# A change to a kernel

A Trainium2 kernel in Tile for eight cores. Each change is traced through the code before it is run; then its result is given, and at the end why.

## The inputs

From the reference program:

~~~python
D_MODEL = 1024
BATCH = 1
SEQ = 1024
DEPTH = 1
CONV_DIM = D_MODEL
CONV_KERNEL = 31
POOL_DIM = D_MODEL
POOL_WINDOWS = (2, 4, 8, 16)
N_POOL_GROUPS = len(POOL_WINDOWS)
POOL_GROUP_DIM = POOL_DIM // N_POOL_GROUPS
POOL_OUT_GROUP_DIM = D_MODEL // N_POOL_GROUPS
D_FF = 2816
FFN_KERNEL = 3
IN_COLS = 2 * CONV_DIM + POOL_DIM + 2 * D_MODEL
EPS = 1e-6
kernel_name = "hybrid_gated_conformer_pool_block"
_drawn_inputs = setup_float32
def setup_float32(seed: int = 0) -> dict:
    key = jax.random.key(0)
    ks = jax.random.split(key, 20)
    f32 = jnp.float32
    nrm = lambda k, shape: jax.random.normal(k, shape, f32)
    L, D = DEPTH, D_MODEL
    return {
        "x": nrm(ks[0], (BATCH, SEQ, D)),
        "w_in": nrm(ks[1], (L, D, IN_COLS)) * D ** -0.5,
        "b_in": nrm(ks[2], (L, IN_COLS)) * 0.02,
        "conv_dw_w": nrm(ks[3], (L, CONV_KERNEL, CONV_DIM)) * CONV_KERNEL ** -0.5,
        "conv_dw_b": nrm(ks[4], (L, CONV_DIM)) * 0.02,
        "conv_ln_g": 1.0 + 0.05 * nrm(ks[5], (L, CONV_DIM)),
        "conv_ln_b": 0.02 * nrm(ks[6], (L, CONV_DIM)),
        "conv_w_out": nrm(ks[7], (L, CONV_DIM, D)) * CONV_DIM ** -0.5,
        "pool_w": nrm(ks[8], (L, N_POOL_GROUPS, POOL_GROUP_DIM, POOL_OUT_GROUP_DIM)) * POOL_GROUP_DIM ** -0.5,
        "pool_scale": 1.0 + 0.05 * nrm(ks[9], (L, D)),
        "mix_w_out": nrm(ks[10], (L, D, D)) * D ** -0.5,
        "norm_mix": 1.0 + 0.05 * nrm(ks[11], (L, D)),
        "ffn_w_up": nrm(ks[12], (L, D, 2 * D_FF)) * D ** -0.5,
        "ffn_dw_w": nrm(ks[13], (L, FFN_KERNEL, 2 * D_FF)) * FFN_KERNEL ** -0.5,
        "ffn_dw_b": nrm(ks[14], (L, 2 * D_FF)) * 0.02,
        "ffn_w_down": nrm(ks[15], (L, D_FF, D)) * D_FF ** -0.5,
        "norm_ffn": 1.0 + 0.05 * nrm(ks[16], (L, D)),
        "norm_final": 1.0 + 0.05 * nrm(ks[17], (D,)),
    }
def setup_float32(seed=0):
    import zlib
    import numpy as np
    out = dict(_drawn_inputs(seed))
    spreads = {}
    factors = {'b_in': 6.445,
     'conv_dw_b': 4.413,
     'conv_ln_g': 2.858,
     'conv_ln_b': 8.0,
     'ffn_dw_b': 4.066,
     'pool_scale': 3.492,
     'norm_ffn': 2.711}
    for name, (base, spread) in spreads.items():
        noise = np.random.default_rng([zlib.crc32(name.encode()), seed]).standard_normal(out[name].shape)
        drawn = base * np.exp(spread * noise) if base else spread * noise
        out[name] = __import__('jax').numpy.asarray(drawn.astype(out[name].dtype))
    for name, factor in factors.items():
        out[name] = (out[name] * factor).astype(out[name].dtype)
    return out
def setup_inputs():
    return {k: jnp.asarray(v).astype(jnp.bfloat16) for k, v in setup_float32(0).items()}
~~~

## The kernel

This version passes the check below. Parts that the changes do not touch are left out, as marked.

~~~python
import concourse.bass as bass
from concourse import mybir
from concourse.libnrt import CoreAddress, get_dma_mask_from_physical, logical_to_physical_core_id
BF = mybir.dt.bfloat16
F32 = mybir.dt.float32
ACT = mybir.ActivationFunctionType
ALU = mybir.AluOpType
ENG = mybir.EngineType
GROUPS = [list(range(8))]
EPS = 1e-6
T = 1024
D = 1024
KW = 31
NS = 36
FM = 256
FX = 384
F0X = 2048
XS = 640
F = 2816
KG = [(0,), (1,), (2, 3), (4, 5), (6, 7)]
XG = [[(0, 4), (1, 5), (2, 6, 3, 7)], [(0, 4, 1, 5), (2, 6, 3, 7)]]
XI = [{k: (g, ks.index(k)) for g, ks in enumerate(gs) for k in ks} for gs in XG]
XK = [0, 4, 1, 5, 2, 6, 3, 7]
KI = {k: (g, ks.index(k)) for g, ks in enumerate(KG) for k in ks}
MESH = ("core_a", "core_b", "hbm")
def input_shard_spec():
    return {
        "conv_dw_w": (None, None, MESH),
        "conv_dw_b": (None, MESH),
    }
def kernel(tc, ins, outs):
    with (
        tc.sbuf_pool(name="sb", bufs=1) as sb,
        tc.sbuf_pool(name="wk", bufs=2) as wk,
        tc.manual_schedule(),
    ):
        steps = _body(tc, tc.nc, ins, outs[0], sb, wk)
        next(steps)
        with tc.psum_pool(name="ps", bufs=8) as psp:
            steps.send((psp, None))
        with tc.psum_pool(name="pacc", bufs=1) as pacc, tc.psum_pool(name="ps2", bufs=5) as psp:
            try:
                steps.send((psp, pacc))
            except StopIteration:
                pass
def _body(tc, nc, ins, out, sb, wk):
    psp, pacc = yield
    def bank(shape, name, dt=F32):
        return psp.tile(shape, dt, tag="ps", name=name)
    epsx = sb.tile([128, 2], F32, name="epsx")
    nc.vector.memset(epsx[:, 0:1], D * EPS)
    nc.vector.memset(epsx[:, 1:2], EPS)
    dum = sb.tile([128, 8], F32, name="dum")
    def preload(func, col, src=None):
        src = epsx[:, 0:1] if src is None else src
        p = src.shape[0]
        nc.scalar.activation(dum[0:p, col:col + 1], src, func, scale=0.0, bias=epsx[0:p, 0:1])
    xo = sb.tile([128, D], BF, name="xo")
    for arm in tc.SwitchCoreId([ENG.SP], n=128):
        rank = arm.logical % 8
        for a, b in ((0, XS), (XS, D)):
            nc.sync.dma_start(out=xo[:, a:b], in_=ins["x"][0, 128 * rank:128 * rank + 128, a:b])
    va0 = sb.tile([8, 128], BF, name="va0")
    nc.scalar.dma_start(out=va0[:], in_=ins["norm_mix"][0].rearrange("(k p) -> k p", p=128))
    cw = sb.tile([KW, 128], BF, name="cw")
    nc.scalar.dma_start(out=cw[:], in_=ins["conv_dw_w"][0])
    preload(ACT.Sqrt, 0)
    wz = sb.tile([128, 512], BF, name="wz")
    nc.vector.memset(wz[:], 0.0)
    def keep_warm(n, name):
        pw = bank([128, 512], name)
        for _ in range(n):
            nc.tensor.matmul(pw[:], lhsT=wz[:, 0:128], rhs=wz[:], start=True, stop=True)
    keep_warm(7, "ps_k0")
    pid_s = nc.sync.partition_id()
    par_s = pid_s % 2
    w_in = ins["w_in"][0].rearrange("(k p) n -> p k n", p=128)
    w_own = [sb.tile([128, 8, 128], BF, name=f"wown{j}") for j in range(3)]
    def load_w(j):
        nc.sync.dma_start(out=w_own[j][:], in_=w_in[:, :, bass.ds(pid_s * 128 + j * 1024, 128)])
    load_w(1)
    load_w(0)
    va1 = sb.tile([6, 128], BF, name="va1")
    b3 = ins["b_in"][0, 0:3072].rearrange("(j r p) -> j r p", r=8, p=128)
    b2 = ins["b_in"][0, 3072:5120].rearrange("(r j p) -> r j p", r=8, p=128)
    nc.sync.dma_start(out=va1[0:3, :], in_=b3[:, bass.ds(pid_s, 1), :].rearrange("j o p -> (j o) p"))
    nc.sync.dma_start(out=va1[3:5, :], in_=b2[bass.ds(pid_s, 1), :, :].rearrange("o j p -> (o j) p"))
    nc.sync.dma_start(out=va1[5:6, :], in_=ins["conv_dw_b"][:])
    ident = sb.tile([128, 128], BF, name="ident")
    nc.gpsimd.memset(ident[:], 0.0)
    nc.gpsimd.affine_select(
# ... lines 92 to 94 left out
    ident32 = sb.tile([128, 128], BF, name="ident32")
    nc.vector.tensor_scalar_mul(ident32[:], ident[:], 32.0)
    hT = [sb.tile([128, 8, len(ks), 128], BF, name=f"hT{g}", tag=f"hT{g}") for g, ks in enumerate(KG)]
    u_ph = sb.tile([128, 4, 256], BF, name="u_ph", tag="u_ph")
    u4 = sb.tile([128, 4, 264], BF, name="u4")
    nc.gpsimd.memset(u4[:, :, 0:8], 0.0)
    snd_p = sb.tile([128, 8, 2, 80], BF, name="snd_p")
    snd_u = sb.tile([128, 8, 128], BF, name="snd_u")
    snd_g = sb.tile([128, 8, 2, 128], BF, name="snd_g", tag="go1")
    rcv_p = sb.tile([128, 8, 2, 80], BF, name="rcv_p")
    rcv_u = sb.tile([128, 8, 128], BF, name="rcv_u")
    rcv_g = sb.tile([128, 8, 2, 128], BF, name="rcv_g", tag="pa1")
    nc.gpsimd.memset(snd_p[:, 0, 0, 0:16], 0.0)
    et = sb.tile([128, 4, NS, 32], BF, name="et", tag="et")
    va_t = sb.tile([128, 8], F32, name="va_t")
    va_b = sb.tile([128, 6], F32, name="va_b")
    def to_columns(dst, src, n):
        pt = bank([128, 64], "ps_t", BF)
        nc.tensor.transpose(pt[:, 0:n], src[0:n, :], ident[0:n, 0:n])
        nc.vector.tensor_copy(dst[:, 0:n], pt[:, 0:n])
    def norm_send(cc, src, ssum, rest, gcol, hs, dst, sems, nm, after=lambda: None):
        sr = sb.tile([128, 2], F32, name=f"sr{nm}")
        nc.scalar.activation(sr[:, 0:1], ssum, ACT.Sqrt, bias=rest)
        after()
        nc.vector.reciprocal(sr[:, 1:2], sr[:, 0:1])
        dt = sb.tile([128, 128], BF, name=f"diag{nm}")
        nc.vector.tensor_scalar_mul(dt[:], ident32[:], sr[:, 1:2])
        pss = []
        for ks in KG:
            ps = bank([128, 2, 128], "ps_x")
            for i, k in enumerate(ks):
                nc.tensor.matmul(
                    ps[:, i, :], lhsT=src[:, 128 * k:128 * k + 128], rhs=dt[:], start=True, stop=True
                )
            pss.append(ps)
        for g, ks in enumerate(KG):
            for i, k in enumerate(ks):
                if g % 2 == 0:
                    nc.vector.tensor_scalar_mul(hs[g][:, i, :], pss[g][:, i, :], gcol(k))
                else:
                    nc.scalar.activation(hs[g][:, i, :], pss[g][:, i, :], ACT.Copy, scale=gcol(k))
            cc.remote_dma_broadcast_einops(
                dst[g][:], hs[g][:], remote_sem=sems[g], repeat="R p k t -> S p R k t"
            )
        for g in range(len(KG)):
            cc.wait_inc(sems[g], 16, acquire=[dst[g][:]])
    def rhs_h(k, h):
        return hT[KI[k][0]][:, 4 * h:4 * h + 4, KI[k][1], :]
    def proj(lhs, h, name):
        ps = bank([128, 512], name)
        for k in range(8):
            nc.tensor.matmul(ps[:], lhsT=lhs(k), rhs=rhs_h(k, h), start=(k == 0), stop=(k == 7))
        return ps
    def uout(h, pg, pv):
        sg = wk.tile([128, 512], BF, name="sg", tag="sg")
        nc.scalar.activation(sg[:], pg[:], ACT.Sigmoid, bias=va_b[:, 1:2])
        nc.vector.scalar_tensor_tensor(
            out=u_ph[:, :, 128 * h:128 * h + 128].rearrange("p q m -> p m q"),
            in0=pv[:].rearrange("p (m q) -> p m q", q=4), scalar=va_b[:, 0:1],
            in1=sg[:].rearrange("p (m q) -> p m q", q=4), op0=ALU.add, op1=ALU.mult,
        )
    cwr = sb.tile([KW, 4, 4, 32], BF, name="cwr")
    rev = sb.tile([KW, 39], BF, name="rev")
# ... lines 158 to 162 left out
    mk = sb.tile([128, 32], BF, name="mk")
# ... lines 164 to 166 left out
    def build_taps():
        ps = bank([128, 4, 39], "ps_w")
        for g in range(4):
            nc.tensor.matmul(
                ps[:, g, :], lhsT=cwr[:, g, :, :].rearrange("k q c -> k (q c)"), rhs=rev[:],
                start=True, stop=True,
            )
        wt = sb.tile([128, 4, NS], F32, name="wt")
        for q in range(4):
            sl = slice(32 * q, 32 * q + 32)
            nc.vector.tensor_copy(wt[sl, :, :], ps[sl, :, 3 - q:39 - q])
        for g in range(4):
            nc.gpsimd.tensor_tensor(
                et[:, g, :, :], mk[:].unsqueeze(1).to_broadcast([128, NS, 32]),
                wt[:, g, :].unsqueeze(2).to_broadcast([128, NS, 32]), ALU.mult,
            )
    def shuffle_in(h):
        ps = bank([128, 4, 128], "ps_si")
        for g in range(4):
            for q in range(4):
                nc.tensor.matmul(
                    ps[32 * q:32 * q + 32, g, :], lhsT=ident[:, 32 * g:32 * g + 32],
                    rhs=u_ph[:, q, 128 * h:128 * h + 128], start=True, stop=True, skip_group_check=True,
                )
        nc.vector.tensor_copy(u4[:, 0:2, 8 + 128 * h:136 + 128 * h], ps[:, 0:2, :])
        nc.scalar.copy(u4[:, 2:4, 8 + 128 * h:136 + 128 * h], ps[:, 2:4, :])
    def conv(h):
        ps = bank([128, 4, 128], "ps_c")
        for g in range(4):
            for j in range(9):
                nc.tensor.matmul(
                    ps[:, g, :], lhsT=et[:, g, 4 * j:4 * j + 4, :].rearrange("p s c -> p (s c)"),
                    rhs=u4[:, g, 8 + 128 * h - j:136 + 128 * h - j], start=(j == 0), stop=(j == 8),
                )
        y4 = wk.tile([128, 4, 128], BF, name="y4", tag="y4")
        nc.vector.tensor_copy(y4[:, 0:2, :], ps[:, 0:2, :])
        nc.scalar.copy(y4[:, 2:4, :], ps[:, 2:4, :])
        return y4
    def shuffle_out(h, y4):
        ps = bank([128, 4, 128], "ps_so")
# ... lines 207 to 214 left out
        if h == 0:
            nc.vector.tensor_scalar_add(dst, src, va_b[:, 5:6])
        else:
            nc.scalar.activation(dst, src, ACT.Identity, bias=va_b[:, 5:6])
    sums = []
    sumt = sb.tile([128, 3200], F32, name="sumt", tag="sumt")
    rcv_pf = rcv_p[:].rearrange("p r x t -> p (r x) t")
    def pool_sum(g):
        prev = sums[g - 1] if g else rcv_pf
        sh = 1 << g
        n = 16 - 4 * g
        lo = 2 * sh - 1
        o = (0, 1280, 2240, 2880)[g]
        cur = sumt[:, o:o + n * 80].rearrange("p (n t) -> p n t", n=n)
        off = 0 if g == 0 else 4
        nc.gpsimd.tensor_tensor(
            cur[:, :, lo:80], prev[:, off:off + n, lo:80], prev[:, off:off + n, lo - sh:80 - sh], ALU.add
        )
        sums.append(cur)
    def pool_fix():
        for g in range(4):
            nc.gpsimd.tensor_tensor(
                sums[g][:, 0:3:2, 16:32], sums[g][:, 0:3:2, 16:32],
                cor[:, g, :].unsqueeze(1).to_broadcast([128, 2, 16]), ALU.mult
            )
    def pool_out(g):
        nc.vector.scalar_tensor_tensor(
            out=pooled[:, 2 * g:2 * g + 2, :].rearrange("p r (x t) -> p (r x) t", x=2),
            in0=sums[g][:, 0:4, 16:80], scalar=1.0 / (2 << g),
            in1=rcv_pf[:, 4 * g:4 * g + 4, 16:80], op0=ALU.mult, op1=ALU.subtract,
        )
    with tc.collective(
        replica_groups=GROUPS, shared_outs=[t[:] for t in hT] + [rcv_p[:], rcv_u[:], rcv_g[:]], sems=8
    ) as cc:
        to_columns(va_t, va0, 8)
        ss = sb.tile([128, 4], F32, name="ss")
        junk = wk.tile([128, D], BF, name="junk", tag="junk")
        nc.scalar.activation(junk[:, 0:XS], xo[:, 0:XS], ACT.Square, accum_out=ss[:, 0:1])
        nc.vector.scalar_tensor_tensor(
            out=junk[:, XS:D], in0=xo[:, XS:D], scalar=1.0, in1=xo[:, XS:D], op0=ALU.mult, op1=ALU.mult,
            accum_out=ss[:, 1:2],
        )
        nc.vector.tensor_scalar_add(ss[:, 2:3], ss[:, 1:2], D * EPS)
        hs0 = [sb.tile([128, len(ks), 128], BF, name=f"hsa{g}", tag=f"hs{g}") for g, ks in enumerate(KG)]
        norm_send(cc, xo, ss[:, 0:1], ss[:, 2:3], lambda k: va_t[:, k:k + 1], hs0, hT, cc.sems[0:5], "a")
        preload(ACT.Sigmoid, 1, hs0[3][:, 1, 0:1])
        identf = sb.tile([128, 128], F32, name="identf")
        nc.vector.tensor_copy(identf[:], ident[:])
        pairf = sb.tile([128, 128], F32, name="pairf")
        for i in range(2):
            nc.vector.tensor_tensor(pairf[:, 64 * i:64 * i + 64], identf[:, 0:64], identf[:, 64:128], ALU.add)
        onesm = sb.tile([128, 128], BF, name="onesm")
        nc.vector.memset(onesm[:], 1.0 / 1024.0)
        onesf = sb.tile([128, 128], F32, name="onesf")
        nc.vector.memset(onesf[:], 1.0)
        nhalf = sb.tile([128, 2], F32, name="nhalf")
        nc.vector.memset(nhalf[:], -0.5)
        corr = sb.tile([128, 8, 4, 16], F32, name="corr")
        io = sb.tile([128, 16], F32, name="io")
# ... lines 274 to 280 left out
        cor = sb.tile([128, 4, 16], F32, name="cor")
        nc.vector.tensor_copy(cor[:], corr[:, bass.ds(pid_v, 1), :, :].rearrange("p o g t -> p (o g) t"))
        hm4 = sb.tile([128, 4], F32, name="hm4")
        nc.vector.memset(hm4[:], 1.0)
        nc.vector.memset(hm4[:, 0:1], 0.0)
        hm = sb.tile([128, 2], F32, name="hm")
        nc.vector.tensor_copy(hm[:, 0:1], hm4[:, bass.ds(pid_v // 2, 1)])
        nc.vector.tensor_scalar(hm[:, 1:2], hm[:, 0:1], -1.0, 1.0, op0=ALU.mult, op1=ALU.add)
        nc.vector.tensor_copy(
            cwr[:], cw[:].rearrange("k (g c) -> k g c", g=4).unsqueeze(2).to_broadcast([KW, 4, 4, 32])
        )
        keep_warm(3, "ps_k1")
        pgv = [[bank([128, 512], "ps_gv") for h in range(2)] for j in range(2)]
        for k in range(8):
            for j in (1, 0):
                for h in range(2):
                    nc.tensor.matmul(
                        pgv[j][h][:], lhsT=w_own[j][:, k, :], rhs=rhs_h(k, h), start=(k == 0), stop=(k == 7)
                    )
            if k == 2:
                to_columns(va_b, va1, 6)
                build_taps()
        vb = sb.tile([24, 128], BF, name="vb")
        w_gab = sb.tile([128, 8, 256], BF, name="w_gab", tag="go0")
        w_p = sb.tile([128, 4, 2, 256], BF, name="w_p", tag="pa0")
        ps_b = sb.tile([128, D], BF, name="ps_b")
        w_u = sb.tile([128, 8, 2, FM], BF, name="w_u")
        vf = sb.tile([4, 2, FM + FX], BF, name="vf")
        gfr = sb.tile([128, 512], BF, name="gfr")
        xe = sb.tile([128, 2, 512], BF, name="xe")
        nc.vector.tensor_copy(w_own[2][0:1, 0, 0:1], hT[4][0:1, 7, 1, 0:1])
        load_w(2)
        nc.sync.dma_start(out=w_gab[:], in_=w_in[:, :, bass.ds(pid_s * 256 + 3072, 256)])
        for i, n in enumerate(("conv_ln_g", "conv_ln_b", "norm_ffn")):
            nc.sync.dma_start(out=vb[8 * i:8 * i + 8, :], in_=ins[n][0].rearrange("(k p) -> k p", p=128))
        def load_full(t, name, parts, which):
            v = ins[name][0].rearrange("(k p) n -> p k n", p=128)
            n = 8 // parts
            for h in which:
                nc.sync.dma_start(out=t[:, n * h:n * h + n, :], in_=v[:, n * h:n * h + n, :])
        nc.sync.dma_start(out=w_p[:], in_=ins["pool_w"][0].rearrange("g (k p) n -> p g k n", p=128))
        nc.sync.dma_start(out=ps_b[:], in_=ins["pool_scale"][0:1, :].to_broadcast([128, D]))
        w_o = sb.tile([128, 8, D], BF, name="w_o", tag="w_o")
        load_full(w_o, "conv_w_out", 4, range(4))
        w_m = sb.tile([128, 8, D], BF, name="w_m", tag="w_m")
        for j in range(2):
            for c0, cols in ((0, bass.ds(pid_s * FM + F * j, FM)), (FM, bass.ds(par_s * FX + F0X + F * j, FX))):
                n = FX if c0 else FM
                nc.sync.dma_start(out=vf[0:3, j, c0:c0 + n], in_=ins["ffn_dw_w"][0, :, cols])
                nc.sync.dma_start(out=vf[3:4, j, c0:c0 + n], in_=ins["ffn_dw_b"][:, cols])
        for e in range(2):
            nc.sync.dma_start(
                out=gfr[64 * e:64 * e + 64, :],
                in_=ins["norm_final"][512 * e:512 * e + 512].unsqueeze(0).to_broadcast([64, 512]),
            )
            for xh in range(2):
# ... lines 337 to 340 left out
        def load_ffn():
            up_v = ins["ffn_w_up"][0].rearrange("(k p) n -> p k n", p=128)
            for k in range(0, 8, 4):
                for j in range(2):
                    nc.sync.dma_start(
                        out=w_u[:, k:k + 4, j, :], in_=up_v[:, k:k + 4, bass.ds(pid_s * FM + F * j, FM)]
                    )
            w_x = sb.tile([128, 8, 2, FX], BF, name="w_x", tag="sumt")
            for j in range(2):
                nc.sync.dma_start(out=w_x[:, :, j, :], in_=up_v[:, :, bass.ds(par_s * FX + F0X + F * j, FX)])
            return w_x
# ... lines 352 to 355 left out
        vb_t = sb.tile([128, 24], F32, name="vb_t")
        to_columns(vb_t, vb, 24)
        vb_c = sb.tile([128, 24], BF, name="vb_c")
        nc.vector.tensor_copy(vb_c[:], vb_t[:])
        lnw = sb.tile([128, 2, 8, 128], BF, name="lnw")
# ... lines 361 to 376 left out
        )
        cc.wait_inc(cc.sems[5], 16, acquire=[rcv_p[:]])
        y0 = conv(0)
        y1 = conv(1)
        def gab(j, h):
            ps = proj(lambda k: w_gab[:, k, 128 * j:128 * j + 128], h, "ps_g")
            nc.scalar.activation(
                snd_g[:, :, j, 64 * h:64 * h + 64], ps[:].rearrange("p (s t) -> p s t", s=8),
                ACT.Sigmoid, bias=va_b[:, 3 + j:4 + j],
            )
# ... lines 387 to 390 left out
        )
        cc.wait_inc(cc.sems[6], 16, acquire=[rcv_u[:]])
        pool_sum(0)
        pool_sum(1)
# ... lines 395 to 399 left out
        sq = sb.tile([128, 8, 128], BF, name="sq", tag="sq")
# ... lines 401 to 411 left out
        cen = sb.tile([128, 8, 128], BF, name="cen")
# ... lines 413 to 419 left out
        st = sb.tile([128, 6], F32, name="st")
# ... lines 421 to 428 left out
        dln = sb.tile([128, 128], F32, name="dln")
# ... lines 430 to 433 left out
        z = sb.tile([128, 8, 128], BF, name="z")
        sz = sb.tile([128, 8, 128], BF, name="sz", tag="sz")
        def silu_in(h):
            c = slice(4 * h, 4 * h + 4)
            nc.vector.tensor_tensor(
                z[:, c, :], cen[:, c, :], pln[:].unsqueeze(1).to_broadcast([128, 4, 128]), ALU.mult
            )
            nc.vector.tensor_tensor(z[:, c, :], z[:, c, :], lnw[:, 1, c, :], ALU.add)
            nc.scalar.activation(sz[:, c, :], z[:, c, :], ACT.Sigmoid)
# ... lines 443 to 447 left out
        )
        cc.wait_inc(cc.sems[7], 16, acquire=[rcv_g[:]])
    for h in range(2):
        c = slice(4 * h, 4 * h + 4)
        nc.vector.tensor_tensor(z[:, c, :], z[:, c, :], sz[:, c, :], ALU.mult)
    pooled = sb.tile([128, 8, 128], BF, name="pooled")
# ... lines 454 to 456 left out
    w_x = load_ffn()
    psp, pacc = yield
    pm = [pacc.tile([128, 512], F32, name=f"ps_m{xh}") for xh in range(2)]
    for xh in range(2):
        nc.tensor.matmul(pm[xh][:], lhsT=ident[:], rhs=xe[:, xh, :], start=True, stop=False, skip_group_check=True)
    def halves(xh, lhs, rhs, last=False):
        for e in range(2):
            nc.tensor.matmul(
                pm[xh][64 * e:64 * e + 64, :], lhsT=lhs, rhs=rhs(512 * e, 512 * e + 512),
                start=False, stop=last, skip_group_check=True,
            )
    gv = rcv_g[:].rearrange("p r j t -> p (r j) t")
    mg = sb.tile([128, 8, 128], BF, name="mg")
    pa = [bank([128, 4, 128], "ps_a") for _ in range(2)]
    def conv_out(q, kh):
        for oo in range(4):
            o = 4 * q + oo
            for k in range(4 * kh, 4 * kh + 4):
                nc.tensor.matmul(
                    pa[q][:, oo, :], lhsT=w_o[:, k, 128 * o:128 * o + 128], rhs=z[:, k, :],
                    start=(k == 0 and oo == 0), stop=(k == 7), skip_group_check=True,
                )
    def gate_a(q):
        t1 = wk.tile([128, 4, 128], BF, name="t1", tag="t1")
        nc.vector.tensor_tensor(t1[:], pa[q][:], gv[:, 4 * q:4 * q + 4, :], ALU.mult)
        return t1
    def pool_mm(q):
# ... lines 484 to 492 left out
        t2 = wk.tile([128, 4, 128], BF, name="t2", tag="t2")
# ... lines 494 to 504 left out
    preload(ACT.Sqrt, 2, sz[:, 7, 0:1])
    def mix(xh, ks):
        for k in ks:
            halves(xh, mg[:, k, 64 * xh:64 * xh + 64], lambda a, b: w_m[:, k, a:b])
    x1b = sb.tile([128, 2, 512], BF, name="x1b")
    s2 = sb.tile([128, 8], F32, name="s2")
    hg = [[sb.tile([128, 8, len(ks), 64], BF, name=f"hg{xh}{g}") for g, ks in enumerate(gs)] for xh, gs in enumerate(XG)]
    hs1 = [[sb.tile([128, len(ks), 64], BF, name=f"hsb{xh}{g}") for g, ks in enumerate(gs)] for xh, gs in enumerate(XG)]
    gcol = vb_t[:, 16:24].rearrange("p (e c) -> p c e", e=2)
    def row_sums(xh, s, col):
        junk = wk.tile([128, 512], BF, name="junk2", tag="junk")
        nc.scalar.activation(junk[:], pm[xh][:], ACT.Square, accum_out=s[:, col:col + 1])
    def row_root(xh, s, col, pn):
        nc.tensor.matmul(pn[:, xh:xh + 1], lhsT=pairf[:], rhs=s[:, col:col + 1], start=True, stop=True)
        nc.scalar.activation(s[:, col + 2:col + 3], pn[:, xh:xh + 1], ACT.Sqrt, bias=epsx[:, 0:1])
        nc.vector.reciprocal(s[:, col + 4:col + 5], s[:, col + 2:col + 3])
    def turn(xh):
        dt = sb.tile([128, 128], BF, name=f"diag{xh}")
        nc.vector.tensor_scalar_mul(dt[:], ident32[:], s2[:, xh + 4:xh + 5])
        res, c = [], 0
        for ks in XG[xh]:
            n = len(ks) // 2
            ps = bank([128, n, 128], "ps_x")
            for i in range(n):
                nc.tensor.matmul(
                    ps[:, i, :], lhsT=x1b[:, xh, 128 * (c + i):128 * (c + i) + 128], rhs=dt[:], start=True, stop=True
                )
            res.append((ps, c, n))
            c += n
        return res
    def send_h(cc, xh, res, s0):
        for g, (ps, c, n) in enumerate(res):
            nc.vector.tensor_tensor(
                hs1[xh][g][:].rearrange("p (c e) t -> p c e t", e=2),
                ps[:].rearrange("p c (e t) -> p c e t", e=2),
                gcol[:, c:c + n, :].unsqueeze(3).to_broadcast([128, n, 2, 64]), ALU.mult,
            )
            cc.remote_dma_broadcast_einops(
                hg[xh][g][:], hs1[xh][g][:], remote_sem=cc.sems[s0 + g], repeat="R p k t -> S p R k t"
            )
    pt = bank([128, 10, 4], "ps_t", BF)
    vf_t = sb.tile([128, 10, 4], F32, name="vf_t")
    for f in range(5):
        for j in range(2):
            nc.tensor.transpose(pt[:, 2 * f + j, :], vf[:, j, 128 * f:128 * f + 128], ident[0:4, 0:4])
    mix(0, range(8))
    row_sums(0, s2, 0)
    nc.vector.tensor_copy(x1b[:, 0, :], pm[0][:])
    pn = bank([128, 2], "ps_n")
    mix(1, range(3))
    with tc.collective(replica_groups=GROUPS, shared_outs=[t[:] for ts in hg for t in ts], sems=5) as cc:
        row_root(0, s2, 0, pn)
        mix(1, range(3, 8))
        ra = turn(0)
        keep_warm(2, "ps_k2")
        send_h(cc, 0, ra, 0)
        row_sums(1, s2, 1)
        nc.vector.tensor_copy(x1b[:, 1, :], pm[1][:])
        row_root(1, s2, 1, pn)
        keep_warm(3, "ps_k3")
        rb = turn(1)
        send_h(cc, 1, rb, 3)
        for g in range(5):
            cc.wait_inc(cc.sems[g], 16, acquire=[(hg[0] + hg[1])[g][:]])
    nc.vector.tensor_copy(vf_t[:], pt[:])
    preload(ACT.Gelu_apprx_tanh, 3, s2[:, 3:4])
    wd_v = ins["ffn_w_down"][0, 0:F0X, :].rearrange("(r f p) n -> f p r n", f=2, p=128)
    w_d0 = [sb.tile([128, len(ks), D], BF, name=f"wd0{g}", tag=f"hT{g}") for g, ks in enumerate(KG)]
    w_d1 = sb.tile([128, 8, D], BF, name="wd1", tag="w_m")
    w_dx = sb.tile([128, 6, D], BF, name="wdx")
    nc.vector.tensor_copy(w_d0[0][0:1, 0, 0:1], hg[1][1][0:1, 7, 3, 0:1])
    for g, ks in enumerate(KG):
        nc.sync.dma_start(out=w_d0[g][:], in_=wd_v[0, :, ks[0]:ks[-1] + 1, :])
    for r in range(0, 8, 4):
        nc.sync.dma_start(out=w_d1[:, r:r + 4, :], in_=wd_v[1, :, r:r + 4, :])
    def load_wdx():
        nc.vector.tensor_copy(w_dx[0:1, 0, 0:1], act[1][0:1, 0, 7, 0:1])
        for i, off in enumerate((par_s * FX + F0X, par_s * (-FX) + (F0X + FX))):
            nc.sync.dma_start(
                out=w_dx[:, 3 * i:3 * i + 3, :],
                in_=ins["ffn_w_down"][0, bass.ds(off, FX), :].rearrange("(x p) n -> p x n", p=128),
            )
    def wd(f, r, a, b):
        if f == 0:
            return w_d0[KI[r][0]][:, KI[r][1], a:b]
        return w_d1[:, r, a:b] if f == 1 else w_dx[:, r, a:b]
    hq = sb.tile([128, 8, 2, 130], BF, name="hq", tag="et")
    def gather_pair():
        prev, own = bass.ds((pid_v // 2 * 2 + 7) % 8, 1), bass.ds(pid_v // 2 * 2, 2)
        o = 0
        for xh in range(2):
            for g, ks in enumerate(XG[xh]):
                k = slice(o % 8, o % 8 + len(ks))
                o += len(ks)
                t = hg[xh][g]
                nc.vector.tensor_copy(
                    hq[:, k, xh, 2:130].rearrange("p k (r t) -> p r k t", r=2), t[:, own, :, :]
                )
                last = t[:, prev, :, 62:64].rearrange("p o k t -> p (o k) t")
                if xh == 0:
                    nc.vector.tensor_scalar_mul(hq[:, k, 0, 0:2], last, hm[:, 0:1])
                    nc.vector.tensor_scalar_mul(hq[:, k, 1, 0:2], t[:, 7, :, 62:64], hm[:, 1:2])
                else:
                    nc.vector.scalar_tensor_tensor(
                        out=hq[:, k, 1, 0:2], in0=last, scalar=hm[:, 0:1], in1=hq[:, k, 1, 0:2],
                        op0=ALU.mult, op1=ALU.add,
                    )
    act = [sb.tile([128, 2, 8, 64], BF, name=f"act{f}", tag=("sq", "sz")[f]) for f in range(2)]
    acts = [sb.tile([128, 2, 8, 64], BF, name=f"acts{f}", tag=("go0", "go1")[f]) for f in range(2)]
    actx = sb.tile([128, 2, 3, 2, 64], BF, name="actx", tag="u_ph")
    actl = sb.tile([128, 3, 2, 64], BF, name="actl", tag="pa1")
    actp = sb.tile([128, 3, 2, 64], BF, name="actp")
    ubt = sb.tile([128, 4 * (2 + T) + 6 * 260], BF, name="ubt", tag="w_o")
    def ub(j, f, h):
        if h is None:
            c = 4 * (2 + T) + (3 * j + f) * 260
            return ubt[:, c:c + 260]
        c = (2 * j + f) * (2 + T)
        return ubt[:, c:c + 2 + T]
    for j in range(2):
        for f in range(2):
            nc.gpsimd.memset(ub(j, f, 0)[:, 0:2], 0.0)
    def up_mm(ps, j, f, h, i):
        k = XK[i]
        if h is None:
            nc.tensor.matmul(
                ps[:, 0:260], lhsT=w_x[:, k, j, 128 * f:128 * f + 128], rhs=hq[:, i, :, :].rearrange("p s t -> p (s t)"),
                start=(i == 0), stop=(i == 7),
            )
        else:
            g, c = XI[h][k]
            nc.tensor.matmul(
                ps[:], lhsT=w_u[:, k, j, 128 * f:128 * f + 128], rhs=hg[h][g][:, :, c, :],
                start=(i == 0), stop=(i == 7),
            )
    def conv3(ps, j, f, h):
        row = 2 * (f + (2 if h is None else 0)) + j
        col = lambda q: vf_t[:, row, q:q + 1]
        b = ub(j, f, h)
        yt = wk.tile([128, 512], F32, name="y", tag="y", bufs=3)
        yb = wk.tile([128, 512], BF, name="yb", tag="yb", bufs=4)
        if h is None:
            y, yo = (t[:, 0:256].rearrange("p (s t) -> p s t", s=2) for t in (yt, yb))
            b = b.rearrange("p (s t) -> p s t", s=2)
            nc.scalar.copy(ub(j, f, h), ps[:, 0:260])
            src = ps[:, 0:260].rearrange("p (s t) -> p s t", s=2)[:, :, 2:130]
            taps = [b[:, :, q:q + 128] for q in range(2)]
        else:
            t0 = 512 * h
            y, yo, src = yt[:], yb[:], ps[:]
            nc.scalar.copy(b[:, t0 + 2:t0 + 514], ps[:])
            taps = [b[:, t0 + q:t0 + q + 512] for q in range(2)]
        nc.scalar.activation(y, src, ACT.Identity, scale=col(2), bias=col(3))
        nc.vector.scalar_tensor_tensor(out=y, in0=taps[1], scalar=col(1), in1=y, op0=ALU.mult, op1=ALU.add)
        nc.vector.scalar_tensor_tensor(out=yo, in0=taps[0], scalar=col(0), in1=y, op0=ALU.mult, op1=ALU.add)
        done[j, f, h] = yb
    half = lambda h: [(j, f, h) for f in range(2) for j in range(2)]
    first = half(0)
    order = first + [(j, f, None) for f in range(3) for j in range(2)] + half(1)
    done = {}
    pss = {g: bank([128, 512], "ps_u") for g in first}
    for i in range(4):
        for g in first:
            up_mm(pss[g], *g, i)
    for g in first:
        for i in range(4, 8):
            up_mm(pss[g], *g, i)
    gather_pair()
    def gelu_gate(f, h):
        n = 256 if h is None else 512
        ge = wk.tile([128, 512], BF, name="ge", tag="ge")
        nc.scalar.activation(ge[:, 0:n], done[0, f, h][:, 0:n], ACT.Gelu_apprx_tanh)
        if h is None:
            nc.vector.tensor_tensor(
                actx[:, :, f, :, :].rearrange("p d s t -> p s d t"),
# ... lines 680 to 682 left out
            return
        eng = nc.gpsimd if h == 0 else nc.vector
        eng.tensor_tensor(act[f][:, h, :, :].rearrange("p s t -> p (s t)"), ge[:], done[1, f, h][:], ALU.mult)
        cc.remote_dma_broadcast_einops(
            acts[f][:, h, :, :], act[f][:, h, :, :], remote_sem=cc.sems[2 * h + f], rearrange="R p S f -> S p R f"
        )
    def own_act(cc):
        nc.vector.tensor_copy(
            actl[:], actx[:, bass.ds(pid_v % 2, 1), :, :, :].rearrange("p o f s t -> p (o f) s t")
        )
        for f in range(2):
            cc.wait_inc(cc.sems[f], 16, acquire=[acts[f][:, 0, :, :]])
        for arm in tc.SwitchCoreId([ENG.Pool], n=128):
            rank, node = arm.logical % 8, arm.node_id_4
            peer = logical_to_physical_core_id(arm.logical - rank + (rank ^ 1), node)
            to = CoreAddress.from_physical(peer)
            cc.remote_dma(
                actp[:], actx[:, (rank ^ 1) % 2, :, :, :], remote_sem=cc.sems[4], pid=to.pnc, routing_id=to.rid,
                dma_engine_mask=get_dma_mask_from_physical(arm.pa.phys, peer),
            )
            cc.wait_inc(
                cc.sems[4], get_dma_mask_from_physical(peer, arm.pa.phys).bit_count(), acquire=[actp[:]]
            )
    s3 = sb.tile([128, 6], F32, name="s3")
    g32 = sb.tile([128, 512], BF, name="g32", tag="z")
    nc.gpsimd.tensor_scalar_mul(g32[:], gfr[:], 32.0)
    with tc.collective(
        replica_groups=GROUPS, shared_outs=[t[:] for t in acts] + [actp[:]], sems=5
    ) as cc:
        late = None
        for g in order:
            if g not in pss:
                pss[g] = bank([128, 512], "ps_u")
                for i in range(8):
                    up_mm(pss[g], *g, i)
            conv3(pss[g], *g)
            if late:
                gelu_gate(*late)
                if late == (1, 0):
                    load_wdx()
                if late == (2, None):
                    own_act(cc)
                late = None
            if g[0] == 1:
                late = g[1:]
        gelu_gate(*late)
        for f in range(2):
            cc.wait_inc(cc.sems[2 + f], 16, acquire=[acts[f][:, 1, :, :]])
    blocks = [(f, r) for f in range(3) for r in range(8 if f < 2 else 6)]
    def down(xh, which):
        for f, r in which:
            if f < 2:
                lhs = acts[f][:, xh, r, :]
            else:
                lhs = (actl if r < 3 else actp)[:, r % 3, xh, :]
            halves(xh, lhs, lambda a, b: wd(f, r, a, b), f == 2 and r == 5)
    senders = [[(1, 4, 1, 0), (4, 8, 1, 1)], [(1, 2, 1, 2), (2, 4, 1, 3), (4, 8, 2, 4)]]
    pieces = [[(0, 0), (1, 0)], [(0, 0), (2, 0), (1, 0), (2, 1)]]
    fin = sb.tile([128, 2, 8, 512], BF, name="fin", tag="w_o")
    x2g = sb.tile([128, 2, 512], F32, name="x2g", tag="pa0")
    yo = sb.tile([128, 2, 512], BF, name="yo", tag="x1b")
    with tc.collective(replica_groups=GROUPS, shared_outs=[fin[:]], sems=6) as cc:
        preload(ACT.Sqrt, 4, act[1][:, 1, 7, 0:1])
        cc.wait_entry_barrier(synchronizes=[fin[:]])
        def norm_out(xh):
            rs = s3[:, xh + 4:xh + 5]
            nc.scalar.activation(yo[:, xh, 0:256], x2g[:, xh, 0:256], ACT.Copy, scale=rs)
            nc.vector.tensor_scalar_mul(yo[:, xh, 256:512], x2g[:, xh, 256:512], rs)
            for arm in tc.SwitchCoreId([ENG.Pool, ENG.SP] + [ENG.Activation] * xh, n=128):
                rank, node = arm.logical % 8, arm.node_id_4
                first = logical_to_physical_core_id(arm.logical - rank, node)
                to = CoreAddress.from_physical(first)
                if rank:
                    _, _, n, s0 = next(s for s in senders[xh] if s[0] <= rank < s[1])
                    w = 512 // n
                    for c in range(n):
                        cc.remote_dma(
                            fin[:, xh, rank, w * c:w * c + w], yo[:, xh, w * c:w * c + w],
                            remote_sem=cc.sems[s0 + c], pid=to.pnc, routing_id=to.rid,
                            dma_engine_mask=get_dma_mask_from_physical(arm.pa.phys, first),
                        )
                    continue
                rows = out[0, 512 * xh:512 * xh + 512, :].rearrange("(R t) n -> t R n", t=64)
                queue = [nc.sync, nc.scalar if xh else nc.sync]
                for e in range(2):
                    queue[e].dma_start(
                        out=rows[:, 0, 512 * e:512 * e + 512], in_=yo[64 * e:64 * e + 64, xh, :]
                    )
                for i, c in pieces[xh]:
                    r0, r1, n, s0 = senders[xh][i]
                    arrivals = sum(
                        get_dma_mask_from_physical(
                            logical_to_physical_core_id(arm.logical + r, node), first
                        ).bit_count() for r in range(r0, r1)
                    )
                    w = 512 // n
                    cc.wait_inc(cc.sems[s0 + c], arrivals, acquire=[fin[:, xh, r0:r1, w * c:w * c + w]])
                    for e in range(2):
                        a = 512 * e + w * c
                        queue[e].dma_start(
                            out=rows[:, r0:r1, a:a + w], in_=fin[64 * e:64 * e + 64, xh, r0:r1, w * c:w * c + w]
                        )
        down(0, blocks)
        row_sums(0, s3, 0)
        nc.vector.tensor_tensor(x2g[:, 0, :], pm[0][:], g32[:], ALU.mult)
        down(1, blocks[:4])
        pn = bank([128, 2], "ps_n")
        row_root(0, s3, 0, pn)
        norm_out(0)
# ... lines 792 to 797 left out
~~~

## The check

Each version is built for the chip and then run in the instruction-level simulator with its race detector on. The run must end, and the outputs must be finite and agree with the reference within bounds. A version can fail by a data race, a semaphore race, a deadlock, NaN or inf, wrong values, a read of memory that it has not written, or a refusal by the build. The simulator fills memory that was never written with NaN and refuses most reads of bytes that still belong to an earlier tile. Tile gives a tile its slot at its first write; tiles of one tag take their slots in the order in which the code first writes them, while other ready work may be reordered; a deadlock over slots is found when the kernel is built. The race detector takes semaphore waits and drains, with what follows from them, as order. Queue order serves between TensorE's matmuls and transposes, except in the row-tile case below; on another engine it does not order a compute instruction's write after an earlier compute instruction's read, whatever the distance. It also counts as data races, when nothing orders them, two engines on one PSUM bank and 32-partition quadrant, reads included; two matmuls from different row tiles of one tiling mode into one bank and quadrant; and two Pool instructions in which different Q7 cores both read or both write the same 16 partitions, the cores being counted from each operand's start partition. A wait on an engine's compute instruction covers its earlier compute instructions. Most reads of SBUF or PSUM bytes last written under another tensor's name are refused, padding included.

## Change 1, to the kernel above

~~~diff
--- before.py
+++ after.py
@@ -38,7 +38,7 @@
         next(steps)
         with tc.psum_pool(name="ps", bufs=8) as psp:
             steps.send((psp, None))
-        with tc.psum_pool(name="pacc", bufs=1) as pacc, tc.psum_pool(name="ps2", bufs=5) as psp:
+        with tc.psum_pool(name="pacc", bufs=1) as pacc, tc.psum_pool(name="ps2", bufs=6) as psp:
             try:
                 steps.send((psp, pacc))
             except StopIteration:
@@ -56,10 +56,20 @@
         p = src.shape[0]
         nc.scalar.activation(dum[0:p, col:col + 1], src, func, scale=0.0, bias=epsx[0:p, 0:1])
     xo = sb.tile([128, D], BF, name="xo")
+    w_in = ins["w_in"][0].rearrange("(k p) n -> p k n", p=128)
+    w_own = [sb.tile([128, 8, 128], BF, name=f"wown{j}") for j in range(3)]
+    va1 = sb.tile([6, 128], BF, name="va1")
+    b3 = ins["b_in"][0, 0:3072].rearrange("(j r p) -> j r p", r=8, p=128)
+    b2 = ins["b_in"][0, 3072:5120].rearrange("(r j p) -> r j p", r=8, p=128)
     for arm in tc.SwitchCoreId([ENG.SP], n=128):
         rank = arm.logical % 8
-        for a, b in ((0, XS), (XS, D)):
-            nc.sync.dma_start(out=xo[:, a:b], in_=ins["x"][0, 128 * rank:128 * rank + 128, a:b])
+        nc.sync.dma_start(out=xo[:], in_=ins["x"][0, 128 * rank:128 * rank + 128, :])
+        for j in (1, 0):
+            c = 128 * rank + 1024 * j
+            nc.sync.dma_start(out=w_own[j][:], in_=w_in[:, :, c:c + 128])
+        nc.sync.dma_start(out=va1[0:3, :], in_=b3[:, rank, :])
+        nc.sync.dma_start(out=va1[3:5, :], in_=b2[rank, :, :])
+        nc.sync.dma_start(out=va1[5:6, :], in_=ins["conv_dw_b"][:])
     va0 = sb.tile([8, 128], BF, name="va0")
     nc.scalar.dma_start(out=va0[:], in_=ins["norm_mix"][0].rearrange("(k p) -> k p", p=128))
     cw = sb.tile([KW, 128], BF, name="cw")
@@ -74,18 +84,8 @@
     keep_warm(7, "ps_k0")
     pid_s = nc.sync.partition_id()
     par_s = pid_s % 2
-    w_in = ins["w_in"][0].rearrange("(k p) n -> p k n", p=128)
-    w_own = [sb.tile([128, 8, 128], BF, name=f"wown{j}") for j in range(3)]
     def load_w(j):
         nc.sync.dma_start(out=w_own[j][:], in_=w_in[:, :, bass.ds(pid_s * 128 + j * 1024, 128)])
-    load_w(1)
-    load_w(0)
-    va1 = sb.tile([6, 128], BF, name="va1")
-    b3 = ins["b_in"][0, 0:3072].rearrange("(j r p) -> j r p", r=8, p=128)
-    b2 = ins["b_in"][0, 3072:5120].rearrange("(r j p) -> r j p", r=8, p=128)
-    nc.sync.dma_start(out=va1[0:3, :], in_=b3[:, bass.ds(pid_s, 1), :].rearrange("j o p -> (j o) p"))
-    nc.sync.dma_start(out=va1[3:5, :], in_=b2[bass.ds(pid_s, 1), :, :].rearrange("o j p -> (o j) p"))
-    nc.sync.dma_start(out=va1[5:6, :], in_=ins["conv_dw_b"][:])
     ident = sb.tile([128, 128], BF, name="ident")
     nc.gpsimd.memset(ident[:], 0.0)
     nc.gpsimd.affine_select(
@@ -115,10 +115,10 @@
     def norm_send(cc, src, ssum, rest, gcol, hs, dst, sems, nm, after=lambda: None):
         sr = sb.tile([128, 2], F32, name=f"sr{nm}")
         nc.scalar.activation(sr[:, 0:1], ssum, ACT.Sqrt, bias=rest)
-        after()
         nc.vector.reciprocal(sr[:, 1:2], sr[:, 0:1])
         dt = sb.tile([128, 128], BF, name=f"diag{nm}")
         nc.vector.tensor_scalar_mul(dt[:], ident32[:], sr[:, 1:2])
+        after()
         pss = []
         for ks in KG:
             ps = bank([128, 2, 128], "ps_x")
@@ -246,7 +246,6 @@
     with tc.collective(
         replica_groups=GROUPS, shared_outs=[t[:] for t in hT] + [rcv_p[:], rcv_u[:], rcv_g[:]], sems=8
     ) as cc:
-        to_columns(va_t, va0, 8)
         ss = sb.tile([128, 4], F32, name="ss")
         junk = wk.tile([128, D], BF, name="junk", tag="junk")
         nc.scalar.activation(junk[:, 0:XS], xo[:, 0:XS], ACT.Square, accum_out=ss[:, 0:1])
@@ -256,7 +255,8 @@
         )
         nc.vector.tensor_scalar_add(ss[:, 2:3], ss[:, 1:2], D * EPS)
         hs0 = [sb.tile([128, len(ks), 128], BF, name=f"hsa{g}", tag=f"hs{g}") for g, ks in enumerate(KG)]
-        norm_send(cc, xo, ss[:, 0:1], ss[:, 2:3], lambda k: va_t[:, k:k + 1], hs0, hT, cc.sems[0:5], "a")
+        norm_send(cc, xo, ss[:, 0:1], ss[:, 2:3], lambda k: va_t[:, k:k + 1], hs0, hT, cc.sems[0:5], "a",
+                  after=lambda: to_columns(va_t, va0, 8))
         preload(ACT.Sigmoid, 1, hs0[3][:, 1, 0:1])
         identf = sb.tile([128, 128], F32, name="identf")
         nc.vector.tensor_copy(identf[:], ident[:])
@@ -297,7 +297,7 @@
                     nc.tensor.matmul(
                         pgv[j][h][:], lhsT=w_own[j][:, k, :], rhs=rhs_h(k, h), start=(k == 0), stop=(k == 7)
                     )
-            if k == 2:
+            if k == 1:
                 to_columns(va_b, va1, 6)
                 build_taps()
         vb = sb.tile([24, 128], BF, name="vb")
@@ -550,23 +550,44 @@
     mix(0, range(8))
     row_sums(0, s2, 0)
     nc.vector.tensor_copy(x1b[:, 0, :], pm[0][:])
+    nc.vector.tensor_copy(vf_t[:], pt[:])
     pn = bank([128, 2], "ps_n")
     mix(1, range(3))
+    hq = sb.tile([128, 8, 2, 130], BF, name="hq", tag="et")
+    def up_mm(ps, j, f, h, i):
+        k = XK[i]
+        if h is None:
+            nc.tensor.matmul(
+                ps[:, 0:260], lhsT=w_x[:, k, j, 128 * f:128 * f + 128], rhs=hq[:, i, :, :].rearrange("p s t -> p (s t)"),
+                start=(i == 0), stop=(i == 7),
+            )
+        else:
+            g, c = XI[h][k]
+            nc.tensor.matmul(
+                ps[:], lhsT=w_u[:, k, j, 128 * f:128 * f + 128], rhs=hg[h][g][:, :, c, :],
+                start=(i == 0), stop=(i == 7),
+            )
+    half = lambda h: [(j, f, h) for f in range(2) for j in range(2)]
+    first = half(0)
     with tc.collective(replica_groups=GROUPS, shared_outs=[t[:] for ts in hg for t in ts], sems=5) as cc:
         row_root(0, s2, 0, pn)
-        mix(1, range(3, 8))
+        mix(1, range(3, 6))
         ra = turn(0)
+        mix(1, range(6, 8))
         keep_warm(2, "ps_k2")
         send_h(cc, 0, ra, 0)
+        for g in range(3):
+            cc.wait_inc(cc.sems[g], 16, acquire=[hg[0][g][:]])
         row_sums(1, s2, 1)
         nc.vector.tensor_copy(x1b[:, 1, :], pm[1][:])
         row_root(1, s2, 1, pn)
-        keep_warm(3, "ps_k3")
+        pss = {g: bank([128, 512], "ps_u") for g in first}
+        for g in first:
+            up_mm(pss[g], *g, 0)
         rb = turn(1)
         send_h(cc, 1, rb, 3)
-        for g in range(5):
-            cc.wait_inc(cc.sems[g], 16, acquire=[(hg[0] + hg[1])[g][:]])
-    nc.vector.tensor_copy(vf_t[:], pt[:])
+        for g in range(3, 5):
+            cc.wait_inc(cc.sems[g], 16, acquire=[hg[1][g - 3][:]])
     preload(ACT.Gelu_apprx_tanh, 3, s2[:, 3:4])
     wd_v = ins["ffn_w_down"][0, 0:F0X, :].rearrange("(r f p) n -> f p r n", f=2, p=128)
     w_d0 = [sb.tile([128, len(ks), D], BF, name=f"wd0{g}", tag=f"hT{g}") for g, ks in enumerate(KG)]
@@ -588,7 +609,6 @@
         if f == 0:
             return w_d0[KI[r][0]][:, KI[r][1], a:b]
         return w_d1[:, r, a:b] if f == 1 else w_dx[:, r, a:b]
-    hq = sb.tile([128, 8, 2, 130], BF, name="hq", tag="et")
     def gather_pair():
         prev, own = bass.ds((pid_v // 2 * 2 + 7) % 8, 1), bass.ds(pid_v // 2 * 2, 2)
         o = 0
@@ -624,19 +644,6 @@
     for j in range(2):
         for f in range(2):
             nc.gpsimd.memset(ub(j, f, 0)[:, 0:2], 0.0)
-    def up_mm(ps, j, f, h, i):
-        k = XK[i]
-        if h is None:
-            nc.tensor.matmul(
-                ps[:, 0:260], lhsT=w_x[:, k, j, 128 * f:128 * f + 128], rhs=hq[:, i, :, :].rearrange("p s t -> p (s t)"),
-                start=(i == 0), stop=(i == 7),
-            )
-        else:
-            g, c = XI[h][k]
-            nc.tensor.matmul(
-                ps[:], lhsT=w_u[:, k, j, 128 * f:128 * f + 128], rhs=hg[h][g][:, :, c, :],
-                start=(i == 0), stop=(i == 7),
-            )
     def conv3(ps, j, f, h):
         row = 2 * (f + (2 if h is None else 0)) + j
         col = lambda q: vf_t[:, row, q:q + 1]
@@ -658,12 +665,9 @@
         nc.vector.scalar_tensor_tensor(out=y, in0=taps[1], scalar=col(1), in1=y, op0=ALU.mult, op1=ALU.add)
         nc.vector.scalar_tensor_tensor(out=yo, in0=taps[0], scalar=col(0), in1=y, op0=ALU.mult, op1=ALU.add)
         done[j, f, h] = yb
-    half = lambda h: [(j, f, h) for f in range(2) for j in range(2)]
-    first = half(0)
     order = first + [(j, f, None) for f in range(3) for j in range(2)] + half(1)
     done = {}
-    pss = {g: bank([128, 512], "ps_u") for g in first}
-    for i in range(4):
+    for i in range(1, 4):
         for g in first:
             up_mm(pss[g], *g, i)
     for g in first:
@@ -736,9 +740,8 @@
             else:
                 lhs = (actl if r < 3 else actp)[:, r % 3, xh, :]
             halves(xh, lhs, lambda a, b: wd(f, r, a, b), f == 2 and r == 5)
-    senders = [[(1, 4, 1, 0), (4, 8, 1, 1)], [(1, 2, 1, 2), (2, 4, 1, 3), (4, 8, 2, 4)]]
-    pieces = [[(0, 0), (1, 0)], [(0, 0), (2, 0), (1, 0), (2, 1)]]
-    fin = sb.tile([128, 2, 8, 512], BF, name="fin", tag="w_o")
+    senders = [[(1, 4, 0, 0), (4, 8, 0, 1)], [(1, 2, 0, 2), (2, 4, 0, 3), (4, 8, 1, 4)]]
+    fin = sb.tile([128, 2, 4, D], BF, name="fin", tag="w_o")
     x2g = sb.tile([128, 2, 512], F32, name="x2g", tag="pa0")
     yo = sb.tile([128, 2, 512], BF, name="yo", tag="x1b")
     with tc.collective(replica_groups=GROUPS, shared_outs=[fin[:]], sems=6) as cc:
@@ -748,40 +751,41 @@
             rs = s3[:, xh + 4:xh + 5]
             nc.scalar.activation(yo[:, xh, 0:256], x2g[:, xh, 0:256], ACT.Copy, scale=rs)
             nc.vector.tensor_scalar_mul(yo[:, xh, 256:512], x2g[:, xh, 256:512], rs)
-            for arm in tc.SwitchCoreId([ENG.Pool, ENG.SP] + [ENG.Activation] * xh, n=128):
+            for arm in tc.SwitchCoreId([ENG.Pool, ENG.SP], n=128):
                 rank, node = arm.logical % 8, arm.node_id_4
                 first = logical_to_physical_core_id(arm.logical - rank, node)
                 to = CoreAddress.from_physical(first)
                 if rank:
-                    _, _, n, s0 = next(s for s in senders[xh] if s[0] <= rank < s[1])
-                    w = 512 // n
-                    for c in range(n):
+                    _, _, by_e, s0 = next(s for s in senders[xh] if s[0] <= rank < s[1])
+                    p = 64 * (rank % 2)
+                    for e in range(2):
                         cc.remote_dma(
-                            fin[:, xh, rank, w * c:w * c + w], yo[:, xh, w * c:w * c + w],
-                            remote_sem=cc.sems[s0 + c], pid=to.pnc, routing_id=to.rid,
+                            fin[p:p + 64, xh, rank // 2, 512 * e:512 * e + 512], yo[64 * e:64 * e + 64, xh, :],
+                            remote_sem=cc.sems[s0 + by_e * e], pid=to.pnc, routing_id=to.rid,
                             dma_engine_mask=get_dma_mask_from_physical(arm.pa.phys, first),
                         )
                     continue
-                rows = out[0, 512 * xh:512 * xh + 512, :].rearrange("(R t) n -> t R n", t=64)
-                queue = [nc.sync, nc.scalar if xh else nc.sync]
+                rows = out[0, 512 * xh:512 * xh + 512, :].rearrange("(i p) n -> p i n", p=128)
                 for e in range(2):
-                    queue[e].dma_start(
-                        out=rows[:, 0, 512 * e:512 * e + 512], in_=yo[64 * e:64 * e + 64, xh, :]
+                    nc.sync.dma_start(
+                        out=rows[0:64, 0, 512 * e:512 * e + 512], in_=yo[64 * e:64 * e + 64, xh, :]
                     )
-                for i, c in pieces[xh]:
-                    r0, r1, n, s0 = senders[xh][i]
+                for r0, r1, by_e, s0 in senders[xh]:
                     arrivals = sum(
                         get_dma_mask_from_physical(
                             logical_to_physical_core_id(arm.logical + r, node), first
                         ).bit_count() for r in range(r0, r1)
                     )
-                    w = 512 // n
-                    cc.wait_inc(cc.sems[s0 + c], arrivals, acquire=[fin[:, xh, r0:r1, w * c:w * c + w]])
-                    for e in range(2):
-                        a = 512 * e + w * c
-                        queue[e].dma_start(
-                            out=rows[:, r0:r1, a:a + w], in_=fin[64 * e:64 * e + 64, xh, r0:r1, w * c:w * c + w]
-                        )
+                    for c in range(1 + by_e):
+                        cols = slice(512 * c, 512 * c + 512) if by_e else slice(0, D)
+                        cc.wait_inc(cc.sems[s0 + c], arrivals * (2 - by_e), acquire=[fin[:, xh, r0 // 2:r1 // 2, cols]])
+                        if r0 == 1:
+                            nc.sync.dma_start(out=rows[64:128, 0, cols], in_=fin[64:128, xh, 0, cols])
+                        if r1 > 2:
+                            i0 = (r0 + 1) // 2
+                            nc.sync.dma_start(
+                                out=rows[:, i0:r1 // 2, cols], in_=fin[:, xh, i0:r1 // 2, cols]
+                            )
         down(0, blocks)
         row_sums(0, s3, 0)
         nc.vector.tensor_tensor(x2g[:, 0, :], pm[0][:], g32[:], ALU.mult)
~~~

### Trace

1. The hunks, in order.
 - Pool `ps2`: `bufs` 5→6.
 - Start: `xo` in one DMA. `w_own[1]`, `w_own[0]` and `va1` move into the SP `SwitchCoreId` arms with static slices, and their dynamic loads go.
 - `norm_send`: `after()` moves past the diagonal. `to_columns(va_t, va0, 8)` becomes that callback.
 - `to_columns(va_b, ...)` and `build_taps()` at k==1 instead of k==2.
 - `vf_t` copy moved up; `hq`, `up_mm`, `half`, `first` moved up.
 - Second collective: `mix(1)` is split around `turn(0)`, the waits on sems 0..2 come before the second half, `keep_warm(3, "ps_k3")` is removed, and `pss` and its i=0 matmuls move inside.
 - Tail: `fin` becomes [128,2,4,1024], with new senders, semaphore counts and output DMAs; Activation leaves the switch.

2. PSUM total. `pacc` holds two names of [128,512] F32, one bank each, and `ps2` takes 6. 2+6 = 8 banks, the Trainium skill's figure for banks per partition. The first phase's 8-bank pool is closed by then.

3. Start loads. For rank 3, j=1: `c` = 384+1024 = 1408, the same as `pid_s * 128 + j * 1024`. `b3` has 3072/(8·128) = 3 rows j, so `b3[:, rank, :]` is [3,128] into `va1[0:3]`. `b2` has 2048/(8·128) = 2 rows, so `b2[rank]` is [2,128] into `va1[3:5]`. `conv_dw_b` is this core's [1,128] shard. All six rows are written. Do the later uses still find their names? `load_w(2)` needs `w_in`, `w_own` and `pid_s`, all defined earlier. Every arm writes the whole of `xo`, columns 0:1024, so both Square halves read written bytes. Closed.

4. Moved callback. `va_t` is first read by `gcol(k)` in the evacuation loops. `after()` now runs before `pss = []`, so the transpose and the `va_t` copy precede those reads in code order and carry a tracked dependency. `reciprocal` and `dt` do not read `va_t`. Banks: `ps_k0`, one `ps_t` and five `ps_x` make 7 of 8. No cycle: the transpose needs only `va0` and `ident`.

5. k==1. Live banks are four `ps_gv`, then `ps_k1`, `ps_t` and `ps_w`, 7 of 8. `cwr` is written before the loop. `va_b` comes from `va1`, loaded in the arms, and is read only later, by `uout` and its successors. The matmuls at k=0 and k=1 leave four accumulation groups open in banks of their own, and `start=True` in `ps_t` or `ps_w` clears only its own bank. That holds.

6. `vf_t` copy. The ten transposes write `pt[:, 2f+j, :]` for f 0..4, j 0..1: all ten rows of four. The copy stands after them, so it reads written PSUM. Its later readers are in `conv3`. The bank of `pt` is now free early.

7. Do the six `ps2` slots run dry? First-write order: `pt`, `pn`, three `ps_x` of `turn(0)`, `ps_k2`, four `ps_u`, two `ps_x` of `turn(1)`. `pt` is released by the moved copy; the three `ps_x` by the multiplies in `send_h(0)`; `ps_k2` after its matmuls; `pn` by the Sqrt in `row_root(1)`, which precedes the `pss` matmuls. At `turn(1)`: 4 `ps_u` + 2 = 6 live, exactly the pool. Would five more tenants be needed before a release? The next is the `pss` of `(0,0,None)`; by then `send_h(1)` has read both `ps_x` banks, and `conv3` also starts freeing the `ps_u` banks. No cycle. With 5 slots this would not fit, which the first hunk accounts for.

8. Are the i=0 matmuls reading arrived data? `up_mm(pss[g], *g, 0)`: k = XK[0] = 0, h = 0, `XI[0][0]` = (0,0), so `hg[0][0][:, :, 0, :]`, acquired by `cc.wait_inc(cc.sems[0], 16, ...)` printed before it. `w_u` was loaded by `load_ffn()` before the phase switch. `hq` is touched only in the `h is None` branch; its first write stays in `gather_pair`. Afterwards `for i in range(1, 4)` and `range(4, 8)` complete i = 0..7 once each, with `start` at 0 and `stop` at 7. `turn(1)` between them writes other banks, so no bits of the open groups are cleared.

9. Could the earlier waits deadlock the cores? `send_h(0)` on each core depends on `turn(0)` and local data; the waits on sems 0..2 follow it. So every core sends its first half without needing anything from the second. `send_h(1)` uses sems 3 and 4, waited as `hg[1][0]` and `hg[1][1]`: all five `hg` tiles are still acquired. `mix(1, range(3,6))` and `range(6,8)` finish blocks 3..7 before `row_sums(1)`. Order closes this.

10. `fin` layout. Bytes: 2·4·1024·2 = 16384 per partition, as 2·8·512·2 before; the tag does not grow. Rank 5, e=1: `p` = 64, so `fin[64:128, xh, 2, 512:1024]` from `yo[64:128, xh, :]`. Rank 6, e=0: `fin[0:64, xh, 3, 0:512]` from `yo[0:64]`. The row index is 128·(R//2)+64·(R%2)+t = 64R+t, so `"(i p) -> p i"` puts it on the right output row. Source and destination partitions differ for odd ranks at e=0; this is a DMA, stepping dim 0 alone, not a lane engine.

11. Counts. xh=0: ranks 1..3 post both halves on sem 0, and the wait is for `arrivals * 2`; ranks 4..7 the same on sem 1. xh=1: rank 1 on sem 2 twice, ranks 2 and 3 on sem 3 twice; ranks 4..7 put e=0 on 4 and e=1 on 5, each waited for `arrivals * 1`. Six semaphores, the highest being 5. Each wait asks for every increment of its semaphore, so no subset can meet it. The count assumes one increment per mask engine and DMA, as the sum of `bit_count()` states.

12. Are unsent bytes read? The acquire for (1,4) names `fin[:, 0, 0:2]`, which includes the never-written `fin[0:64, 0, 0]`. The reads are `fin[64:128, xh, 0, cols]` when r0 is 1, and `fin[:, xh, i0:r1 // 2, cols]` with i0 = 1 for (1,4) and (2,4), 2 for (4,8). Rank 0's rows go out from `yo[64 * e:...]`. Thus `fin[0:64, xh, 0]` is never read, and slots 1..3 are complete. The eight 64-row blocks of `out` are each written once per half.

13. Engines. The output DMAs now sit only on SP, which is in `[ENG.Pool, ENG.SP]`; no Activation instruction remains in the arms, so its removal leaves no orphan. `yo` is written by Scalar and Vector before the switch. Lines 792-797 are left out and bear only on the xh=1 tail.

14. Weighing. No fault appears on the printed lines. The riskiest new access is the early read of `hg[0][0]` by the four `ps_u` matmuls, closed by the moved `cc.wait_inc(cc.sems[g], 16, acquire=[hg[0][g][:]])`. Next is the fully used six-slot pool at `turn(1)`, closed by the earlier release of `pt` and of `pn`. A remaining doubt is the 64-partition remote DMA's increment count. The forecast is a pass.

Verdict before the run: it passes the check (chance of passing: 82 in 100).

### Result

The version passed the check.

## Why change 1 passed

A near version deadlocked:

~~~text
concourse.bass_interp.DeadlockException: Deadlock detected!
Tile ps_x_1634 (needed by I-1635, InstMatmult from kernel.py::529) is waiting for a slot of tag 'ps' of pool 'ps2' (bufs=5); all of that tag's slots are held by ps_t_1546, ps_u_1624, ps_u_1625, ps_u_1626, ps_u_1627.
If the tiles on a line above must be live at the same time, raise bufs= for their tag or give some of them another tag.
Core 0, ins I-1636, InstMatmult from kernel.py::529 deadlocked waiting for instruction I-1635, InstMatmult from kernel.py::529 to start in instruction I-1636
[cut]
~~~

From that version to this one:

~~~diff
--- before.py
+++ after.py
@@ -39,5 +39,5 @@
         with tc.psum_pool(name="ps", bufs=8) as psp:
             steps.send((psp, None))
-        with tc.psum_pool(name="pacc", bufs=1) as pacc, tc.psum_pool(name="ps2", bufs=5) as psp:
+        with tc.psum_pool(name="pacc", bufs=1) as pacc, tc.psum_pool(name="ps2", bufs=6) as psp:
             try:
                 steps.send((psp, pacc))
@@ -551,4 +551,5 @@
     row_sums(0, s2, 0)
     nc.vector.tensor_copy(x1b[:, 0, :], pm[0][:])
+    nc.vector.tensor_copy(vf_t[:], pt[:])
     pn = bank([128, 2], "ps_n")
     mix(1, range(3))
@@ -576,4 +577,6 @@
         keep_warm(2, "ps_k2")
         send_h(cc, 0, ra, 0)
+        for g in range(3):
+            cc.wait_inc(cc.sems[g], 16, acquire=[hg[0][g][:]])
         row_sums(1, s2, 1)
         nc.vector.tensor_copy(x1b[:, 1, :], pm[1][:])
@@ -584,7 +587,6 @@
         rb = turn(1)
         send_h(cc, 1, rb, 3)
-        for g in range(5):
-            cc.wait_inc(cc.sems[g], 16, acquire=[(hg[0] + hg[1])[g][:]])
-    nc.vector.tensor_copy(vf_t[:], pt[:])
+        for g in range(3, 5):
+            cc.wait_inc(cc.sems[g], 16, acquire=[hg[1][g - 3][:]])
     preload(ACT.Gelu_apprx_tanh, 3, s2[:, 3:4])
     wd_v = ins["ffn_w_down"][0, 0:F0X, :].rearrange("(r f p) n -> f p r n", f=2, p=128)
~~~

The place most easily broken is the bank budget at `rb = turn(1)`, now that four `ps_u` tiles are first written before it. They stay held until `conv3`, far below, because their accumulation still has i = 1 to 7 to run.

The near version's message names the cause: `ps_x_1634` waits for a `ps` slot while `ps_t_1546` and four `ps_u` hold all five. There `nc.vector.tensor_copy(vf_t[:], pt[:])`, the last read of `pt`, stood after the collective, and a tile keeps its slot until that read. Here the copy stands before `pn`, so `pt` is released early, and `bufs=6` leaves two slots for the two `ps_x` of `turn(1)`. With the two `pacc` banks that is 8, the PSUM page's total. The message gives the holders of the slots; that the late copy is what keeps `pt` follows from the order of the code.

The near version also declared the counts on `cc.sems[0]` to `cc.sems[2]` only after `up_mm(pss[g], *g, 0)`. `cc.wait_inc` here only declares a count, and this core's later reads and writes of the acquired buffer wait for it while earlier ones do not, so those reads of `hg[0][0]` would likely have raced; the build stopped first, so this was not run. The passing version declares these counts after `send_h(cc, 0, ra, 0)`, before the matmuls.

On a chip. No chip run of this version is shown, and a pass in the simulator leaves that open.

The trace in hindsight. The forecast was right. Step 7 decided it: 4 `ps_u` + 2 `ps_x` = 6, with `pt` released by the moved copy. Step 8 closed the early read of `hg[0][0]`.

Step 10 names only part of the pushes that change partitions: even ranks at e=1 also send `yo[64:128]` to `fin[0:64]`. Two statements in step 7 go beyond the evidence or fall short. "With 5 slots this would not fit" was not run with the copy moved: the message shows five slots failing while `ps_t_1546` is still held. Its "First-write order" also leaves out the two `ps_a` and the two `ps_b` tiles, which come before `pt`.

The simulator pass settles the doubt in step 14 about the 64-partition remote DMA's count for this checker. Step 13 set aside the left-out tail.

To carry over. When matmuls that open long-lived PSUM tiles move ahead of other tiles of the same tag, count the held slots at that point, including any tile whose last read is printed later. Check too that the `cc.wait_inc` acquiring their operands is printed before them.
